# A change to a kernel

A Trainium2 kernel in raw Bass. Each change is traced through the code before it is run; then its result is given, and at the end why.

## The inputs

From the reference program:

~~~python
D_MODEL = 1024
BATCH = 1
SEQ = 256
DEPTH = 1
DEC_BATCH = 8
DEC_SEQ = 1
PAST_LEN = 2048
PAGE_SIZE = 128
N_BRANCH = 4
BR_WIDTH = D_MODEL // 2
N_GROUPS = 4
GROUP_CH = BR_WIDTH // N_GROUPS
CHUNK = 128
CONV_B_WIDTH = 3
POOL_WINDOWS = (2, 4, 8, 16)
POOL_STATE = max(POOL_WINDOWS) - 1
CONF_WIDTH = 31
N_EXPERTS = 64
TOP_K = 8
N_EXPERT_GROUPS = 8
TOPK_GROUPS = 4
D_EXPERT = D_MODEL // 4
D_SHARED = D_EXPERT
ROUTED_SCALE = 2.5
EPS = 1e-6
A_COLS = 2 * BR_WIDTH
B_COLS = 3 * BR_WIDTH
C_COLS = BR_WIDTH
D_COLS = 2 * BR_WIDTH
G_COLS = N_BRANCH * D_MODEL
IN_COLS = A_COLS + B_COLS + C_COLS + D_COLS + G_COLS
IN_SPLITS = (A_COLS, A_COLS + B_COLS, A_COLS + B_COLS + C_COLS, A_COLS + B_COLS + C_COLS + D_COLS)
kernel_name = "hybrid_gated_conv_pool_chunkmlp_moe_decoder_step"
~~~

The reference program's inputs, by name, type and shape:

~~~text
x_prompt: float32 [1, 256, 1024]
x_sample: float32 [8, 1, 1024]
state_conv: float32 [1, 8, 2, 512]
state_pool: float32 [1, 8, 15, 512]
state_conf: float32 [1, 8, 30, 512]
c_prompt: float32 [1, 1024]
c_sample: float32 [8, 1024]
ada_w: float32 [1, 1024, 6144]
ada_b: float32 [1, 6144]
norm1_g: float32 [1, 1024]
norm2_g: float32 [1, 1024]
w_in: float32 [1, 1024, 8192]
sgu_ln_g: float32 [1, 512]
sgu_ln_b: float32 [1, 512]
sgu_w: float32 [1, 4, 128, 128]
sgu_b: float32 [1, 4, 128]
conv_w: float32 [1, 3, 512]
pool_w: float32 [1, 4, 128, 128]
pool_scale: float32 [1, 512]
conf_w: float32 [1, 31, 512]
conf_b: float32 [1, 512]
conf_ln_g: float32 [1, 512]
conf_ln_b: float32 [1, 512]
w_branch: float32 [1, 4, 512, 1024]
w_out: float32 [1, 1024, 1024]
router_w: float32 [1, 1024, 64]
router_bias: float32 [1, 64]
e_gate: float32 [1, 64, 1024, 256]
e_up: float32 [1, 64, 1024, 256]
e_down: float32 [1, 64, 256, 1024]
s_gate: float32 [1, 1024, 256]
s_up: float32 [1, 1024, 256]
s_down: float32 [1, 256, 1024]
final_g: float32 [1024]
~~~

## The kernel

This version passes the check below. Parts that the changes do not touch are left out, as marked.

~~~python
from contextlib import ExitStack
import numpy as np
import concourse.bass as bass
from concourse import mybir
F32 = mybir.dt.float32
F32R = mybir.dt.float32r
I32 = mybir.dt.int32
BF16 = mybir.dt.bfloat16
ALU = mybir.AluOpType
ACT = mybir.ActivationFunctionType
AX = mybir.AxisListType
P = 128
D = 1024
KT = D // P
BR = D // 2
CT = BR // P
SEQ = 256
NS = 8
TOK = SEQ + NS
TILES = [(0, P), (P, P), (2 * P, NS)]
NC_ROWS = NS + 1
HC, HP, HF = 2, 15, 30
NE = 64
NG = 8
TOPG = 4
FE = D // 4
EPS = 1e-6
ROUTED_SCALE = 2.5
BLK = 512
UNIT = BLK // 2
ADA_TILE = 32
ADA_COLS = BLK // 4
RING = 4
NBANK = 8
R_CONFW, R_CONVW, R_CONFB, R_CLNG, R_CLNB, R_PSC, R_N1G, R_ADAB = 0, 31, 34, 35, 36, 37, 38, 40
NPROW = 44
BR_ORDER = (2, 1, 0, 3)
BLOCKS = ([("win", j) for j in (1, 7, 6, 3, 4, 5, 2, 0)]
          + [x for k in BR_ORDER for x in (("win", 8 + 2 * k), ("win", 9 + 2 * k), ("br", k))]
          + [("out", 0), ("out", 1)])
SPLIT = [(kind, j, h) for kind, j in BLOCKS for h in range(2)]
SPLIT_AT = {u: i for i, u in enumerate(SPLIT)}
FIRST_UNIT = SPLIT[0]
K_HALVES = SPLIT[0:2]
FIRST_BRANCH = SPLIT_AT["win", 8 + 2 * BR_ORDER[0], 0]
PER_BRANCH = 6
AHEAD = 4
BEHIND = 3
MIX_JOBS = ((2, 0), (0, 0), (2, 1), (0, 1), (1, 0), (1, 1))
MIX_ORDER = (2, 0, 1)
FINAL_ORDER = (2, 0, 1)
# ... lines 52 to 66 stand in the diff
        elif kind == "win":
            k, half = (j - 8) // 2, (j - 8) % 2
            means = half == 0 and k == BR_ORDER[3]
            out += (["cmean"] if means else []) + [("zg", k, 4 * half + c) for c in range(2)]
            out += (["cvar"] if means else []) + [("zg", k, 4 * half + c) for c in range(2, CT)]
            if half == 0:
                out.append(("ada", 4 + 2 * BR_ORDER.index(k)))
        elif kind == "br":
            n = BR_ORDER.index(j)
            out += [("pr", j, d) for d in range(4)] + [("ada", 5 + 2 * n)] + [("pr", j, d) for d in range(4, KT)]
    for t, j in MIX_JOBS:
        out.append(("mix", t, j))
        if (t, j) == (0, 1):
            out += [("h2T", 2, h) for h in range(2)]
    out += [("h2T", 0, h) for h in range(2)] + ["logit_first"] + [("h2T", MIX_ORDER[-1], h) for h in range(2)]
    out += ["logit", ("shared_gate", 0), "slot", ("shared_up", 0), "order", ("shared_gate", 1), "sort_turn", "sort", ("shared_up", 1), "lists"]
    return out
JOBS = jobs_of_mixer()
JOB = {name: i for i, name in enumerate(JOBS)}
FIRST_BANK = (LIST_BANK - JOB["lists"]) % NBANK
SORT_BANK, LAST_SHARED_BANK = 2, 4
BANK_OF_LATE_JOB = {"sort_turn": SORT_BANK, "sort": SORT_BANK, ("shared_up", 1): LAST_SHARED_BANK}
def banks_of_mixer():
    used = [0] * NBANK
    out = {}
    for name in JOBS:
        b = BANK_OF_LATE_JOB.get(name, (JOB[name] + FIRST_BANK) % NBANK)
        out[name] = b, used[b]
        used[b] += 1
    return out, used
BANK_OF_JOB, USES_OF_BANK = banks_of_mixer()
assert BANK_OF_JOB["order"][0] == SORT_BANK
def bank_of(name):
    return BANK_OF_JOB[name]
def last_job(u, q):
    kind, j, h = u
    if kind == "br":
        return "pr", j, 4 * h + 2 * q + 1
    if kind == "out":
        return "mix", MIX_JOBS[-1][0], j
    if j < 8:
        return "z", j, 2 * h + q
    return "zg", (j - 8) // 2, 4 * (j % 2) + 2 * h + q
BIG = 4096.0
OUTSIDE = 4096.0
CAP = P
ROUNDS = -(-TOK // CAP)
UNROLL = 4
NPARAM = 8
HALF = CAP // 2
QUARTER = CAP // 4
FIXED = 2
GROUPS = NE // UNROLL - 1
LIGHT_GROUPS = 2
FULL_GROUPS = GROUPS - LIGHT_GROUPS
ROWS_OF_JOB = (CAP, QUARTER, HALF, QUARTER)
ROWS_OF_LIGHT_JOB = (QUARTER, HALF, QUARTER, HALF)
ROWS_OF_FIRST_JOB = (CAP, CAP, QUARTER, HALF)
LARGE = FIXED + FULL_GROUPS
OVER_QUARTER = LARGE + FULL_GROUPS + 2 * LIGHT_GROUPS + 1
SHARED_FROM = 3
RANK_SCALE = float(1 << 20)
LAST = NE // UNROLL - 1
SUMS_FROM = SHARED_FROM + 2
SUMMED = LAST - SUMS_FROM
SCATTERED = NE - UNROLL - SUMMED
SUM_STEPS = 12
LAST_ROWS_AT = (0, 0, HALF, QUARTER)
LAST_BANKS = ((5, 6), (0, 1))
SAMPLE_BANK = LIST_BANK
# ... lines 137 to 140 left out
def bass_decoder_step(nc, x_prompt, x_sample, state_conv, state_pool, state_conf, c_prompt, c_sample,
# ... lines 142 to 147 left out
    with ExitStack() as ctx:
# ... lines 149 to 176 left out
        gluP = take(CT * (HF + TOK)).rearrange("p (c t) -> p c t", c=CT)
        zcP = take(CT * (HP + TOK)).rearrange("p (c t) -> p c t", c=CT)
        AT_CGP = used[0]
        cgP = take(CT * (HC + TOK)).rearrange("p (c t) -> p c t", c=CT)
        convH = take(CT * NS * HC).rearrange("p (c s h) -> p c s h", c=CT, h=HC)
        poolH = take(CT * NS * HP).rearrange("p (c s h) -> p c s h", c=CT, h=HP)
        confH = take(CT * NS * HF).rearrange("p (c s h) -> p c s h", c=CT, h=HF)
# ... lines 184 to 192 left out
        AT_LN, AT_SGU = AT_V + 3 * BR, AT_V + 5 * BR
# ... lines 194 to 196 left out
        sgub, poolw, wsT = [mid[:, AT_SGU + n * BR:AT_SGU + (n + 1) * BR].rearrange("p (g q) -> p g q", g=CT) for n in range(3)]
# ... lines 198 to 204 left out
        w00 = sb("w00", [NS, CT])
# ... lines 206 to 233 left out
        wdiag = keys[0:NS, 0, 0:CT * NS].rearrange("p (c s) -> p c s", c=CT)
# ... lines 235 to 253 left out
        hist = mT[:, :, :].rearrange("p k t -> p (k t)")[:, 0:4 * BR].rearrange("p (n c) -> p n c", n=4)
# ... lines 255 to 257 left out
        wsr = bc[:, 0, 0:BR].rearrange("p (g q) -> p g q", g=CT)
# ... lines 259 to 279 left out
        prod = xnf[:, 544:784].rearrange("p (s h) -> p s h", s=NS)
# ... lines 281 to 307 left out
        names = """cnt_ready ld_c ya_ready v_stored row_out rows_spread sh_load ld_mod2 consts tables_zero x2_sq
                   sh_down_load h2_stored up_done down_done shared_done x_xt x_w tokens_in to_token_ready bank3_copied bank4_gated y_high_ready sum_full sum_chain token_step last_sum x_fin x_gated x_added
                   fin_ready out_done pool_chain ld_stage wg_masked states_done w_hi w_lo h2_ready
# ... lines 311 to 318 left out
        S = {n: sem(n) for n in names}
# ... lines 320 to 325 left out
        def await_full(eng, name):
            b, before = bank_of(name)
            eng.wait_ge(bank_full[b], before + 1)
            return psum[:, b, :]
        def free(ins, name):
            return ins.then_inc(bank_free[bank_of(name)[0]], 1)
# ... lines 332 to 419 left out
        def _(sp):
            sp.dma_start(crow[0:NS], c_sample).then_inc(S["ld_c"], 16)
            sp.dma_start(crow[NS:NC_ROWS], c_prompt).then_inc(S["ld_c"], 16)
            def load(dst, src, name):
                sp.dma_start(dst, src).then_inc(S[name], 16)
# ... lines 425 to 427 left out
            def load_parameters():
                load(wsr, sgu_w[0].rearrange("g p q -> p g q"), "ld_stage")
                load(hist[0:NS * HC, 0, :], state_conv[0].rearrange("s h c -> (s h) c"), "ld_stage")
                load(hist[0:NS * HP, 1, :], state_pool[0].rearrange("s h c -> (s h) c"), "ld_stage")
                for a in range(2):
                    load(hist[0:4 * HF, 2 + a, :], state_conf[0, 4 * a:4 * a + 4].rearrange("s h c -> (s h) c"), "ld_stage")
# ... lines 434 to 436 left out
                with nc.allow_non_contiguous_dma(reason="one weight per group"):
                    load(w00[:], sgu_w[0, :, 0, 0:1].rearrange("g a -> a g").to_broadcast([NS, CT]), "ld_param")
# ... lines 439 to 449 left out
            for i, u in enumerate(SPLIT):
# ... lines 451 to 473 left out
            for a, w in enumerate((s_gate, s_up)):
                sp.dma_start(sh_gu[:, :, a, :], w[0].rearrange("(p k) f -> p k f", k=KT)).then_inc(S["sh_load"], 16)
            sp.wait_ge(S["consts"], 2)
            for table in (y_even, y_odd):
                for t0, p, a in ((0, P, 2), (SEQ, NS, 1)):
# ... lines 479 to 530 left out
            def load_added():
                sp.wait_ge(S["x_sc"], 16 * NE * (ROUNDS - 1))
                for t, (t0, n) in enumerate(TILES):
# ... lines 534 to 536 left out
            for m, t in enumerate(FINAL_ORDER):
                t0, n = TILES[t]
                sp.wait_ge(S["fin_ready"], m + 1)
                dst = y_sample[:, 0, :] if t == 2 else y_prompt[0, t0:t0 + n, :]
                sp.dma_start(dst, x_sb[0:n, t, :]).then_inc(S["out_done"], 16)
            sp.wait_ge(S["out_done"], 3 * 16)
        @block.gpsimd
        def _(pool):
# ... lines 545 to 585 left out
            g.memset(gluP[:, :, 0:HF], 0.0)
            g.memset(zcP[:, :, 0:HP], 0.0)
            g.memset(cgP[:, :, 0:HC], 0.0)
# ... lines 589 to 592 left out
            pool.wait_ge(S["ld_stage"], 5 * 16)
            g.affine_select(out=wsr, in_=wsr, compare_op=ALU.is_ge, fill=0.0, base=0,
                            pattern=[[0, CT], [-1, P]], channel_multiplier=1).then_inc(S["wg_masked"], 1)
            with nc.allow_non_contiguous_dma(reason="history rows"):
                g.dma_start(conv_s[0, :, 0:HC - 1, :], state_conv[0, :, 1:HC, :]).then_inc(S["states_done"], 16)
                g.dma_start(pool_s[0, :, 0:HP - 1, :], state_pool[0, :, 1:HP, :]).then_inc(S["states_done"], 16)
                g.dma_start(conf_s[0, :, 0:HF - 1, :], state_conf[0, :, 1:HF, :]).then_inc(S["states_done"], 16)
            def spread(i):
                await_freed(pool, ("ada", 5 + 2 * i))
                if i == 0:
                    await_freed(pool, "wsT")
# ... lines 604 to 607 left out
                g.dma_start(h_table[i:i + 1], mod[NS:NC_ROWS, i * D:(i + 1) * D]).then_inc(S["row_out"], 16)
# ... lines 609 to 614 left out
            for m, t in enumerate(MIX_ORDER):
# ... lines 616 to 685 left out
        def _(pe):
            mm = nc.tensor.matmul
            def claim(name):
                b, before = bank_of(name)
                need(pe, bank_free[b], before)
                return psum[:, b, :]
            def full(ins, name):
                ins.then_inc(bank_full[bank_of(name)[0]], 1)
# ... lines 694 to 704 left out
            def turn(out, src, rows):
                return nc.tensor.transpose(out, src, ident[0:rows, 0:rows])
            pe.wait_ge(S["consts"], 1)
            pe.wait_ge(S["c_silu"], 1)
            out = claim("cT")
            for k in range(KT):
                last = turn(out[:, k * NC_ROWS:(k + 1) * NC_ROWS], crow[:, k * P:(k + 1) * P], NC_ROWS)
            full(last, "cT")
            await_freed(pe, "cT")
            def ada_first(half, pairs):
                if pairs[0] == 0:
                    claim(("ada_first", half))
                out = psum[:, bank_of(("ada_first", half))[0], :]
                for k in range(2 * pairs[0], 2 * pairs[-1] + 2):
# ... lines 719 to 725 left out
                    else:
                        full(last, ("ada_first", half))
            def first_mod_turned(half):
                out = claim(("modT", half))
                for a in range(2):
                    pe.wait_ge(S["first_mod_ready"], 2 * half + a + 1)
                    last = turn(out[:, a * P:(a + 1) * P], first_mod[:, 2 * a + half, :], P)
                full(last, ("modT", half))
            def ada(j):
                pe.wait_ge(ada_full[j % 4], 16 * (j // 4 + 2))
                w = ada_view(j)
                out = claim(("ada", j))
                for k in range(KT):
                    for q in range(4):
                        last = mm(out[q * ADA_TILE:q * ADA_TILE + NC_ROWS, 0:ADA_COLS], cT[:, k, 0:NC_ROWS], w[:, k, q * ADA_COLS:(q + 1) * ADA_COLS],
                                  start=(k == 0), stop=(k == KT - 1), tile_position=(0, q * ADA_TILE))
                full(last, ("ada", j))
            def rows_turned(m):
                out = claim(("hT", m))
                for a in range(2):
                    k = 2 * m + a
                    for t in range(2):
                        last = turn(out[:, a * SEQ + t * P:a * SEQ + (t + 1) * P], xn[:, t, k * P:(k + 1) * P], P)
                full(last, ("hT", m))
            ada_first(0, range(2))
            pe.wait_ge(S["x_norm"], 3)
            for m in range(3):
                rows_turned(m)
            ada_first(0, range(2, 3))
            rows_turned(3)
            out = claim("hT_samples")
            for k in range(KT):
                last = turn(out[:, k * NS:(k + 1) * NS], xn[0:NS, 2, k * P:(k + 1) * P], NS)
            full(last, "hT_samples")
            pe.wait_ge(S["ld_prow"], 9 * 16)
            out = claim("prow0")
            for c in range(CT):
                last = turn(out[:, c * NPROW:(c + 1) * NPROW], prow[:, c * P:(c + 1) * P], NPROW)
            full(last, "prow0")
            ada_first(0, range(3, 4))
            first_mod_turned(0)
            def first_columns(half, cs, ks):
                j = FIRST_UNIT[1]
                w = {c: [x[:, :, (c % 2) * P:(c % 2 + 1) * P] for x in parts("win", j, half, c // 2)] for c in cs}
                if half == 0 and ks[0] == 0:
                    for c in cs:
                        claim(("z", j, c))
                for k in ks:
                    pe.wait_ge(S["h_split"], CT * half + k + 1)
                    for c in cs:
                        last = mm3(psum[:, bank_of(("z", j, c))[0], 0:TOK], [x[:, k, :] for x in w[c]],
                                   [as_r(hT_hi[:, CT * half + k, :]), as_r(hT[:, CT * half + k, :])],
                                   start=(half == k == 0), stop=(half == 1 and k == CT - 1))
                        if half == 1 and k == CT - 1:
                            full(last, ("z", j, c))
                return last
            first_columns(0, (0, 1), range(CT)).then_inc(S["first_half_used"], 1)
            ada_first(1, range(3))
            first_columns(0, (2,), range(CT))
            ada_first(1, range(3, 4))
            first_columns(0, (3,), range(2))
            first_mod_turned(1)
            first_columns(0, (3,), range(2, CT)).then_inc(S["first_half_used"], 1)
            first_columns(1, (0, 1), range(CT))
            first_columns(1, (2, 3), range(CT))
            STATE_AFTER = {("z", 3, 1): ("st_conf", ("z", 6, CT - 1), gluP, SEQ, HF + NS),
                           ("z", 5, 1): ("st_conv", ("z", 4, CT - 1), cgP, SEQ, HC + NS),
                           ("z", 2, 1): ("st_pool", ("z", 5, CT - 1), zcP, SEQ, HP + NS)}
            def columns(j, names, first=0):
                for c, name in enumerate(names, first):
                    if name in STATE_AFTER:
                        state(*STATE_AFTER[name])
                    w = parts("win", j, c // 2, c % 2)
                    out = claim(name)
                    for k in range(KT):
                        last = mm3(out[:, 0:TOK], [x[:, k, :] for x in w], [as_r(hT_hi[:, k, :]), as_r(hT[:, k, :])],
                                   start=(k == 0), stop=(k == KT - 1))
                    full(last, name)
            def state(name, made_of, src, at, n):
                await_freed(pe, made_of)
                out = claim(name)
# ... lines 807 to 826 stand in the diff
                        for c in range(CT):
                            last = turn(out[0:n, c * P:(c + 1) * P], v_cols[:, c, t0:t0 + n], P)
                        full(last, ("vt", t))
            pe.wait_ge(S["v_ready"], 1)
            pe.wait_ge(S["ws_ready"], 1)
            for c in range(CT):
                out = claim(("sg", c))
                for t in range(2):
                    mm(out[:, t * P:(t + 1) * P], v_sb[:, t, c * P:(c + 1) * P], wsT[:, c, :], start=True, stop=True)
                last = mm(out[:, SEQ:TOK], v_sb[0:NS, 2, c * P:(c + 1) * P], wdiag[:, c, :], start=True, stop=True)
                full(last, ("sg", c))
            pe.wait_ge(S["ld_param"], NPARAM * 16)
            pe.wait_ge(S["pooled_ready"], CT)
            for c in range(CT):
                out = claim(("pw", c))
                full(mm(out[:, 0:TOK], poolw[:, c, :], ybr[:, 2, c, :], start=True, stop=True), ("pw", c))
            for n, k in enumerate(BR_ORDER):
                if n == 3:
                    pe.wait_ge(S["dconv_ready"], 1)
                    out = claim("cmean")
                    for c in range(CT):
                        last = mm(out[:, 0:TOK], cmean[:, :], dcv[:, c, :], start=(c == 0), stop=(c == CT - 1))
                    full(last, "cmean")
                columns(8 + 2 * k, [("zg", k, c) for c in range(2)])
                if n == 3:
                    pe.wait_ge(S["sq_ready"], 1)
                    out = claim("cvar")
                    for c in range(CT):
                        last = mm(out[:, 0:TOK], cmean[:, :], tmpT[:, c, :], start=(c == 0), stop=(c == CT - 1))
                    full(last, "cvar")
                columns(8 + 2 * k, [("zg", k, c) for c in range(2, CT)], 2)
                ada(4 + 2 * n)
                columns(9 + 2 * k, [("zg", k, CT + c) for c in range(CT)])
                pe.wait_ge(S["y_split"], n + 1)
                for d in range(KT):
                    if d == CT:
                        ada(5 + 2 * n)
                    w = parts("br", k, d // 4, d // 2 % 2)
                    out = claim(("pr", k, d))
                    at = d % 2 * P
                    for c in range(CT):
                        last = mm3(out[:, 0:TOK], [x[:, c, at:at + P] for x in w], [as_r(y_hi[:, c, :]), as_r(ybr[:, k, c, :])],
                                   start=(c == 0), stop=(c == CT - 1))
                    full(last, ("pr", k, d))
            def turn_h(t):
                t0, n = TILES[t]
                pe.wait_ge(S["h2_ready"], MIX_ORDER.index(t) + 1)
                for h in range(2):
                    out = claim(("h2T", t, h))
                    for k in range(4 * h, 4 * h + 4):
                        last = turn(out[:, (k % 4) * n:(k % 4 + 1) * n], xn[0:n, t, k:D:KT], n)
                    full(last, ("h2T", t, h))
            def mix(t, j, h, ks):
                t0, n = TILES[t]
                w = parts("out", j, h)
                out = psum[0:n, bank_of(("mix", t, j))[0], h * UNIT:(h + 1) * UNIT].rearrange("p (q n) -> p q n", q=2)
                for k in ks:
                    if (t, j, h) == (2, 0, 0):
                        pe.wait_ge(S["m_split"], k + 1)
                    last = mm3(out, [as_r(m_hi[:, k, t0:t0 + n]), as_r(mT[:, k, t0:t0 + n])], [x[:, k] for x in w], start=(k == 0), stop=(k == KT - 1))
                return last
            for t in MIX_ORDER:
                claim(("mix", t, 0))
            for ks in (range(CT), range(CT, KT)):
                for t in MIX_ORDER:
                    mix(t, 0, 0, ks)
            for t, j in MIX_JOBS:
                if j:
                    claim(("mix", t, j))
                    mix(t, j, 0, range(KT))
                full(mix(t, j, 1, range(KT)), ("mix", t, j))
# ... lines 898 to 906 left out
            out = claim("logit_first")
            logits(out, MIX_ORDER[0], range(KT))
            await_freed(pe, ("h2T", MIX_ORDER[1], 1))
            full(logits(out, MIX_ORDER[1], range(KT)), "logit_first")
            turn_h(MIX_ORDER[2])
            out = claim("logit")
# ... lines 913 to 915 left out
            full(last, "logit")
            def shared_product(name, a, j, ks=range(KT)):
                if ks[0] == 0:
                    claim((name, j))
# ... lines 920 to 922 left out
                if ks[-1] == KT - 1:
                    full(last, (name, j))
# ... lines 925 to 927 left out
            out = claim("slot")
# ... lines 929 to 940 left out
            full(last, "slot")
            shared_product("shared_up", 1, 0, range(6, KT))
            def order_of_experts():
                pe.wait_ge(S["sort_rank"], 1)
                out = claim("order")
                full(mm(out[:, 0:NE], expert[:, :], to_job[:, 0, :], start=True, stop=True), "order")
            def turn_for_sort():
                pe.wait_ge(S["sort_in"], 1)
                out = claim("sort_turn")
                for t in range(3):
                    last = turn(out[:, t * P:(t + 1) * P], slot_gate[:, t].rearrange("p a e -> p (a e)"), P)
                full(last, "sort_turn")
            def sort():
                await_freed(pe, "sort_turn")
                out = claim("sort")
                for t in range(3):
                    last = mm(out[:, t * P:(t + 1) * P], slot_gate_T[:, t, :], to_job[:].rearrange("p a e -> p (a e)"), start=True, stop=True)
                full(last, "sort")
# ... lines 959 to 970 left out
            claim("lists")
# ... lines 972 to 991 left out
            def turn_rows(i, j):
# ... lines 993 to 996 left out
                for k in range(KT):
                    last = turn(psum[:, 5 + k // 4, (k % 4) * P:(k % 4 + 1) * P], xg[j][:, k:D:KT], P)
# ... lines 999 to 1019 left out
            def turn_act(i, j):
# ... lines 1021 to 1023 left out
                if rows_used(i, j) == QUARTER:
                    turn(psum[:, 2, 0:P], act[:, j % 2, 0:P], P).then_inc(S["tact_done"], 1)
                    return
                for h in range(2):
                    last = turn(psum[:, 2, h * P:(h + 1) * P], act[:, j % 2, h:FE:2], P)
# ... lines 1029 to 1102 left out
            def last_sums():
# ... lines 1104 to 1108 left out
                for h in range(2):
                    mm(psum[SAMPLE_TILE * h:SAMPLE_TILE * h + NS, SAMPLE_BANK, :], ident[0:NS, 0:NS], fin_y[0:NS, 2, h * BLK:(h + 1) * BLK],
# ... lines 1111 to 1168 left out
            def extra(r, e, n):
# ... lines 1170 to 1175 left out
                for k in range(KT):
                    last = turn(psum[:, 5 + k // 4, (k % 4) * P:(k % 4 + 1) * P], xg[0][:, k:D:KT], P)
# ... lines 1178 to 1184 left out
                for h in range(2):
                    last = turn(psum[:, 2, h * P:(h + 1) * P], act[:, 0, h:FE:2], P)
# ... lines 1187 to 1194 left out
        def _(ac):
# ... lines 1196 to 1200 left out
            def load(dst, src, name):
                ac.dma_start(dst, src).then_inc(S[name], 16)
            F = nc.scalar.activation
            load(x_sb[:, 0:2, :], x_prompt[0].rearrange("(t p) d -> p t d", p=P), "ld_x")
            load(x_sb[0:NS, 2, :], x_sample[:, 0, :], "ld_x")
# ... lines 1206 to 1214 left out
            def row_norm(src_sem, value, done):
                ac.wait_ge(src_sem, value)
                for t, (t0, n) in enumerate(TILES):
# ... lines 1218 to 1246 left out
            for m in range(KT // 2):
                b = await_full(ac, ("hT", m))
                free(F(hT[:, 2 * m:2 * m + 2, 0:SEQ], b[:, :].rearrange("p (a t) -> p a t", a=2), ACT.Copy), ("hT", m))
            b = await_full(ac, "hT_samples")
            free(F(hT[:, :, SEQ:TOK], b[:, 0:KT * NS].rearrange("p (k s) -> p k s", k=KT), ACT.Copy), "hT_samples")
            await_freed(ac, "hT_samples")
            ac.sem_inc(S["h_raw"], 1)
            for half in range(2):
                split_until(2 * half + 1)
                ac.wait_ge(S["g1_ready"], half + 1)
                for k in range(4 * half, 4 * half + 4):
                    await_freed(ac, ("hT", k // 2))
                    F(hT[:, k, 0:SEQ], hT[:, k, 0:SEQ], ACT.Identity, scale=G1[:, k, NS:NC_ROWS], bias=S1[:, k, NS:NC_ROWS]).then_inc(S["h_prompt"], 1)
# ... lines 1260 to 1263 left out
            def z_out(j, func, dst, reader):
                for c in range(CT):
# ... lines 1266 to 1269 left out
                    free(F(dst(c), b[:, 0:TOK], func), ("z", j, c))
                    if c == 0 and j == 3:
                        state_rows("st_conf", st_conf, HF, conf_p, conf_s)
                    if c == 0 and j == 5:
                        state_rows("st_conv", st_conv, HC, conv_p, conv_s)
            def state_rows(name, rows, h, prompt, sample):
                b = await_full(ac, name)
                free(F(rows[0:h + NS, :], b[0:h + NS, :], ACT.Copy), name)
                await_freed(ac, name)
                ac.dma_start(prompt[0, 0], rows[0:h, :]).then_inc(S["st_stored"], 16)
                ac.dma_start(sample[0, :, h - 1, :], rows[h:h + NS, :]).then_inc(S["st_stored"], 16)
# ... lines 1281 to 1291 left out
            ac.dma_start(chunk_v_s[0, :, 0, :], v_sb[0:NS, 2, :]).then_inc(S["v_stored"], 16)
            z_out(5, ACT.Copy, lambda c: zcP[:, c, HP:], None)
            for c in range(CT):
                while_pe_on("win", 2, c // 2, c % 2)
                if c == 1:
                    state_rows("st_pool", st_pool, HP, pool_p, pool_s)
# ... lines 1298 to 1311 left out
            for n, k in enumerate(BR_ORDER):
# ... lines 1313 to 1317 left out
                for d in range(KT):
# ... lines 1319 to 1322 left out
                    free(F(sg[:, d, :], b[:, 0:TOK], ACT.Sigmoid), ("zg", k, d))
                    if n == 3 and d == 1:
                        b = await_full(ac, "cvar")
                        free(F(stat[:, 0, :], b[:, 0:TOK], ACT.Sqrt, bias=epsc[:, 0:1]), "cvar")
# ... lines 1327 to 1337 left out
            def h2_out(t):
                t0, n = TILES[t]
                for h in range(2):
                    b = await_full(ac, ("h2T", t, h))
                    free(F(hT[:, 4 * h:4 * h + 4, t0:t0 + n], b[:, 0:4 * n].rearrange("p (k c) -> p k c", k=4), ACT.Copy), ("h2T", t, h))
            for m, t in enumerate(MIX_ORDER):
# ... lines 1344 to 1350 left out
            def scores(name, tiles):
# ... lines 1352 to 1355 left out
                free(last, name)
# ... lines 1357 to 1359 left out
            def shared_silu(j):
                b = await_full(ac, ("shared_gate", j))
                free(F(sh_silu[:, j, :], b[:, 0:TOK], ACT.Silu), ("shared_gate", j))
# ... lines 1363 to 1404 left out
            def raw_out(j):
                e = UNROLL * LAST + j
                n, a, rows = rows_used(LAST, j), min(j, 1), rows_of_last(j)
# ... lines 1408 to 1410 left out
                if n == QUARTER:
                    for q in range(4):
# ... lines 1413 to 1417 left out
                        last = F(raw_rows[rows, a, q * FE:(q + 1) * FE], psum[q * n:(q + 1) * n, b, at:at + FE], ACT.Copy)
                else:
                    F(raw_rows[rows, a, 0:BLK], psum[CAP - n:CAP, 3, :], ACT.Copy).then_inc(S["bank3_copied"], 1)
                    ac.wait_ge(S["down_done"], 2 * e + 2)
                    ac.wait_ge(S["bank4_gated"], j + 1)
                    last = F(raw_rows[rows, a, BLK:D], psum[0:n, 4, :], ACT.Copy)
# ... lines 1424 to 1458 left out
            for m, t in enumerate(FINAL_ORDER):
# ... lines 1460 to 1464 left out
        def _(ve):
# ... lines 1466 to 1483 left out
            free(V.tensor_copy(cT[:, :, 0:NC_ROWS], b[:, 0:KT * NC_ROWS].rearrange("p (k r) -> p k r", k=KT)), "cT")
# ... lines 1485 to 1502 left out
            def ada_out(j):
# ... lines 1504 to 1507 left out
                free(last, ("ada", j))
            def by_column(row):
                return prm[:, :, row].unsqueeze(2).to_broadcast([P, CT, NC_ROWS])
            def first_mod_out(half):
                if half == 0:
                    b = await_full(ve, "prow0")
                    free(V.tensor_copy(prm[:].rearrange("p c r -> p (c r)"), b[:, 0:CT * NPROW]), "prow0")
# ... lines 1515 to 1521 left out
                free(V.tensor_tensor(shift, b[:, 0], by_column(R_ADAB + half), ALU.add), ("ada_first", half))
                free(V.tensor_tensor(gain, b[:, 1], by_column(R_ADAB + 2 + half), ALU.add), ("modT", half))
# ... lines 1524 to 1529 left out
            def h_samples(k):
                if k == 0:
                    ve.wait_ge(S["h_raw"], 1)
                link(V.tensor_tensor(hT[:, k, SEQ:TOK], hT[:, k, SEQ:TOK], G1[:, k, 0:NS], ALU.mult))
                V.tensor_tensor(hT[:, k, SEQ:TOK], hT[:, k, SEQ:TOK], S1[:, k, 0:NS], ALU.add).then_inc(S["h_ready"], 1)
            ve.wait_ge(S["x_sq"], 1)
            link(V.reciprocal(st[:, :, 2], st[:, :, 1]))
            for t, (t0, n) in enumerate(TILES):
# ... lines 1538 to 1541 left out
                for k in range(CT * half, CT * half + CT):
                    h_samples(k)
                    if k % CT:
                        h_low(k - 1)
                h_low(CT * half + 3)
                lows_until(2 * half + 2)
            def v_stats(t):
                n = TILES[t][1]
                b = await_full(ve, ("vt", t))
                link(V.bn_stats(bns[0:n, t, 0:6], b[0:n, :]))
                return V.bn_aggr(st[0:n, t, 4:6], bns[0:n, t, 0:6])
            def v_scaled(t):
                n = TILES[t][1]
                free(V.tensor_scalar(v_sb[0:n, t, :], psum[0:n, bank_of(("vt", t))[0], :], st[0:n, t, 4:5], st[0:n, t, 7:8], ALU.subtract, ALU.mult), ("vt", t))
            def v_affine(t, a, op):
                n = TILES[t][1]
                return V.tensor_tensor(v_sb[0:n, t, :], v_sb[0:n, t, :], lnv[0:n, a, :], op)
            def sample_conv(c):
                w = prm[:, c, R_CONFW:R_CONFW + HF].unsqueeze(1).to_broadcast([P, NS, HF])
                link(V.tensor_tensor(prod, confH[:, c, :, :], w, ALU.mult))
                link(V.tensor_reduce(dcv[:, c, SEQ:], prod, AX.X, ALU.add))
                link(V.scalar_tensor_tensor(dcv[:, c, SEQ:], gluP[:, c, HF + SEQ:], col(c, R_CONFW + HF), dcv[:, c, SEQ:], ALU.mult, ALU.add))
                mark(V.tensor_scalar(dcv[:, c, SEQ:], dcv[:, c, SEQ:], col(c, R_CONFB), None, ALU.add))
            short = [0] * CT
            def short_taps(h):
                for c in range(CT):
                    w = col(c, R_CONVW + h)
                    past = convH[:, c, :, h] if h < HC else cgP[:, c, HC + SEQ:]
                    if h == 0:
                        V.tensor_scalar(ybr[:, 1, c, 0:SEQ], cgP[:, c, 0:SEQ], w, None, ALU.mult)
                        short[c] = mark(V.tensor_scalar(ybr[:, 1, c, SEQ:], past, w, None, ALU.mult))
                    else:
                        ve.wait_ge(S["dve_chain"], short[c])
                        V.scalar_tensor_tensor(ybr[:, 1, c, 0:SEQ], cgP[:, c, h:h + SEQ], w, ybr[:, 1, c, 0:SEQ], ALU.mult, ALU.add)
                        short[c] = mark(V.scalar_tensor_tensor(ybr[:, 1, c, SEQ:], past, w, ybr[:, 1, c, SEQ:], ALU.mult, ALU.add))
            def pooled(c):
                win = 2 << c
                await_freed(ve, ("z", 5, c))
                src = zcP[:, c, :]
                for r in range(c + 1):
                    d = 1 << r
                    dst = sums[:, r % 2, :]
                    link(V.tensor_tensor(dst[:, 2 * d - 1:HP + SEQ], src[:, 2 * d - 1:HP + SEQ], src[:, d - 1:HP + SEQ - d], ALU.add))
                    src = dst
                own = zcP[:, c, HP:HP + SEQ]
                V.scalar_tensor_tensor(ybr[:, 2, c, win - 1:SEQ], src[:, HP + win - 1:HP + SEQ], 1.0 / win, own[:, win - 1:], ALU.mult, ALU.subtract)
                link(V.tensor_tensor(src[:, HP:HP + win - 1], src[:, HP:HP + win - 1], rc[:, 0:win - 1], ALU.mult))
                V.tensor_tensor(ybr[:, 2, c, 0:win - 1], src[:, HP:HP + win - 1], own[:, 0:win - 1], ALU.subtract)
                new = zcP[:, c, HP + SEQ:]
                part = prod[:, :, 0]
                if win > 2:
                    link(V.tensor_reduce(part, poolH[:, c, :, HP - win + 1:HP], AX.X, ALU.add))
                else:
                    link(V.tensor_copy(part, poolH[:, c, :, HP - 1]))
                link(V.tensor_tensor(part, part, new, ALU.add))
                V.scalar_tensor_tensor(ybr[:, 2, c, SEQ:], part, 1.0 / win, new, ALU.mult, ALU.subtract).then_inc(S["pooled_ready"], 1)
            taps = [0] * CT
            def conf_taps(h):
                for c in range(CT):
                    w = col(c, R_CONFW + h)
                    if h == 0:
                        taps[c] = mark(V.tensor_scalar(dcv[:, c, 0:SEQ], gluP[:, c, 0:SEQ], w, col(c, R_CONFB), ALU.mult, ALU.add))
                    else:
                        ve.wait_ge(S["dve_chain"], taps[c])
                        taps[c] = mark(V.scalar_tensor_tensor(dcv[:, c, 0:SEQ], gluP[:, c, h:h + SEQ], w, dcv[:, c, 0:SEQ], ALU.mult, ALU.add))
            for c in range(CT):
                while_pe_on("win", 1, c // 2, c % 2)
            ve.wait_ge(S["ld_param"], NPARAM * 16)
            for c in range(CT):
                last = V.tensor_scalar(wdiag[:, c, :], ident[0:NS, 0:NS], w00[:, c:c + 1], None, ALU.mult)
# ... lines 1612 to 1625 stand in the diff
            for c in range(CT):
                b = await_full(ve, ("z", 6, c))
# ... lines 1628 to 1638 stand in the diff
                    await_freed(ve, ("vt", c))
                    link(v_affine(c, 0, ALU.mult))
                    last = v_affine(c, 1, ALU.add)
                if c == 2:
                    last.then_inc(S["v_ready"], 1)
            await_freed(ve, ("z", 6, CT - 1))
            for c in range(CT):
                b = await_full(ve, ("z", 4, c))
                await_freed(ve, ("z", 3, c))
                free(V.tensor_tensor(cgP[:, c, HC:], b[:, 0:TOK], tmpT[:, c, :], ALU.mult), ("z", 4, c))
                while_pe_on("win", 4, c // 2, c % 2)
                sample_conv(c)
            await_freed(ve, ("z", 4, CT - 1))
            for c in range(CT):
                while_pe_on("win", 5, c // 2, c % 2)
                if c <= HC:
                    short_taps(c)
            for c in range(CT):
                b = await_full(ve, ("z", 2, c))
                ve.wait_ge(S["dve_chain"], short[c])
                free(V.tensor_tensor(ybr[:, 1, c, :], b[:, 0:TOK], ybr[:, 1, c, :], ALU.mult), ("z", 2, c))
                while_pe_on("win", 2, c // 2, c % 2)
                if c < 2:
                    pooled(c)
            for c in range(CT):
                while_pe_on("win", 0, c // 2, c % 2)
                if c < 2:
                    pooled(2 + c)
            for c in range(CT):
                b = await_full(ve, ("sg", c))
                V.tensor_tensor(ybr[:, 0, c, 0:SEQ].rearrange("p (t q) -> p t q", t=2), b[:, 0:SEQ].rearrange("p (t q) -> p t q", t=2),
                                sgub[:, c:c + 1, :].to_broadcast([P, 2, P]), ALU.add)
                free(V.tensor_scalar(ybr[:, 0, c, SEQ:], b[:, SEQ:TOK], sgub[:, c, 0:1], None, ALU.add), ("sg", c))
                await_freed(ve, ("sg", c))
                await_freed(ve, ("z", 0, c))
                V.tensor_tensor(ybr[:, 0, c, :], ybr[:, 0, c, :], tmpT[:, c, :], ALU.mult).then_inc(S["ya_ready"], 1)
            for c in range(CT):
                b = await_full(ve, ("pw", c))
                free(V.tensor_scalar(ybr[:, 2, c, :], b[:, 0:TOK], col(c, R_PSC), None, ALU.mult), ("pw", c))
            def merged_low(q):
                d = 2 * q
                ve.wait_ge(S["m_hi_ready"], q + 1)
                V.tensor_tensor(as_r(mT[:, d:d + 2, :]), mT[:, d:d + 2, :], as_r(m_hi[:, d:d + 2, :]).bitcast(F32), ALU.subtract).then_inc(S["m_split"], 2)
            next_tap = [0]
            def more_taps(n):
                for h in range(next_tap[0], next_tap[0] + n):
                    conf_taps(h)
                next_tap[0] += n
            for n, k in enumerate(BR_ORDER):
                if n == 3:
                    b = await_full(ve, "cmean")
                    free(V.tensor_tensor(dcv[:, :, :], dcv[:, :, :], b[:, 0:TOK].unsqueeze(1).to_broadcast([P, CT, TOK]), ALU.subtract), "cmean")
                for d in range(KT):
                    while_pe_on("win", 8 + 2 * k + d // 4, d // 2 % 2, d % 2)
                    if n < 3:
                        more_taps(1)
                    if d == (5 if n == 3 else 2):
                        ve.wait_ge(S["y_hi_ready"], n + 1)
                        V.tensor_tensor(as_r(ybr[:, k]), ybr[:, k], as_r(y_hi).bitcast(F32), ALU.subtract).then_inc(S["y_split"], 1)
                    if n == 3 and d == 2:
                        await_freed(ve, "cvar")
                        link(V.reciprocal(stat[:, 1, :], stat[:, 0, :]))
                        V.tensor_tensor(dcv[:, :, :], dcv[:, :, :], stat[:, 1:2, :].to_broadcast([P, CT, TOK]), ALU.mult).then_inc(S["dn_ready"], 1)
                    if d == 3:
                        if n == 0:
                            ve.wait_ge(S["ld_mod2"], 16)
                        ada_out(4 + 2 * n)
                        if n in (1, 2):
                            more_taps(1)
                if n in (1, 2):
# ... lines 1709 to 1712 left out
                for d in range(KT):
# ... lines 1714 to 1716 left out
                    free(V.tensor_tensor(to[:, d, :], b[:, 0:TOK], sg[:, d, :], ALU.mult), ("pr", k, d))
# ... lines 1718 to 1724 left out
                    if n:
                        await_freed(ve, ("pr", k, d))
                        ins = V.tensor_tensor(mT[:, d - 1:d + 1, :], mT[:, d - 1:d + 1, :], sg[:, d - 1:d + 1, :], ALU.add)
# ... lines 1728 to 1735 left out
            assert next_tap[0] == HF + 1
# ... lines 1737 to 1739 left out
            for t, j in MIX_JOBS:
# ... lines 1741 to 1744 left out
                free(V.tensor_tensor(xn[0:n, t, a], b[0:n, :], rows_of(0, t, n, a.start, a.stop), ALU.mult), ("mix", t, j))
# ... lines 1746 to 1809 left out
            def take_counts():
                b = psum[:, bank_of("slot")[0], :]
                V.tensor_reduce(cnt_f[:, 0:1], b[:, 3 * NE:4 * NE], AX.X, ALU.max)
                free(V.scalar_tensor_tensor(keys[:, 0, :], b[:, 3 * NE:4 * NE], float(NE), key_bias[:], ALU.mult, ALU.add), "slot")
# ... lines 1814 to 1849 left out
            def rows_beyond():
                for rows, places in ((HALF, LARGE), (QUARTER, OVER_QUARTER)):
                    link(V.tensor_scalar(keys[:, 1, :], keys[:, 0, :], float(NE * (rows + 1)) - 0.5, None, ALU.is_gt))
# ... lines 1853 to 1886 left out
            def gated_out(j):
                e = UNROLL * LAST + j
                n, a, rows = rows_used(LAST, j), min(j, 1), rows_of_last(j)
                ve.wait_ge(S["down_done"], 2 * e + 2)
                ve.wait_ge(S["scattered"], 16 * (SCATTERED if j else scattered_before(LAST, 0, 1)))
                def gate(c0, c1, p0, bank, at=0):
                    return V.tensor_tensor(y_rows[rows, a, c0:c1], psum[p0:p0 + n, bank, at:at + c1 - c0], bc[p0:p0 + n, 3, c0:c1], ALU.mult)
# ... lines 1894 to 1921 left out
            def rows_to_tokens():
                ve.wait_ge(S["lst_ready"], NE)
                V.tensor_copy(token_of[:, 0:1], idx[:, 0, :])
                for j in range(1, UNROLL):
                    rows = rows_of_last(j)
                    at = rows.start % HALF
                    last = V.tensor_copy(token_of[rows, 1:2], idx[at:at + rows_used(LAST, j), j, :])
# ... lines 1929 to 1952 left out
            def order_out():
                b = await_full(ve, "order")
                free(V.tensor_copy(order_i[:], b[0:1, 0:NE]), "order")
            def sort_back():
                b = await_full(ve, "sort_turn")
                free(V.tensor_copy(slot_gate_T.rearrange("p t c -> p (t c)"), b[:, 0:3 * P]), "sort_turn")
            def sort_out():
# ... lines 1960 to 1962 left out
                free(V.tensor_tensor(rest, b[:, :, 1, :], tab_job[:, :, :, 2], ALU.subtract), "sort")
# ... lines 1964 to 2011 left out
            def shared_act(j):
                b = await_full(ve, ("shared_up", j))
                await_freed(ve, ("shared_gate", j))
                free(V.tensor_tensor(sh_actT[:, j, :], b[:, 0:TOK], sh_silu[:, j, :], ALU.mult), ("shared_up", j))
# ... lines 2016 to 2044 left out
            def shift_smaller():
# ... lines 2046 to 2048 left out
                for a, b, kinds in ((0, LIGHT_GROUPS, ROWS_OF_LIGHT_JOB), (LIGHT_GROUPS, GROUPS, ROWS_OF_JOB)):
                    for j, rows in enumerate(kinds):
                        last = V.tensor_scalar(by_job[:, :, a:b, j], by_job[:, :, a:b, j], float(CAP - rows), None, ALU.add)
# ... lines 2052 to 2068 left out
            def add_extra():
                ve.wait_ge(S["x_fin"], 3 * 16)
                for t, (t0, n) in enumerate(TILES):
# ... lines 2072 to 2077 left out
            for m, t in enumerate(FINAL_ORDER):
# ... lines 2079 to 2094 left out
            for m, t in enumerate(FINAL_ORDER):
# ... lines 2096 to 2104 left out
_OUTS = [(1, SEQ, D), (NS, 1, D), (1, 1, HC, BR), (1, 1, HP, BR), (1, 1, HF, BR),
         (1, NS, HC, BR), (1, NS, HP, BR), (1, NS, HF, BR), (1, NS, 1, BR)]
def kernel(**inputs):
# ... lines 2108 to 2115 left out
    for i, shape in enumerate(_OUTS):
# ... lines 2117 to 2123 left out
~~~

## The check

Each version is built for the chip and then run in the instruction-level simulator with its race detector on. The run must end, and the outputs must be finite and agree with the reference within bounds. A version can fail by a data race, a semaphore race, a deadlock, NaN or inf, wrong values, a read of memory that it has not written, or a refusal by the build. The simulator fills memory that was never written with NaN and refuses most reads of bytes that still belong to an earlier tile.

## Change 1, to the kernel above

~~~diff
--- before.py
+++ after.py
@@ -52,15 +52,16 @@
 X2_AT = {t: MIX_JOBS.index((t, 1)) + 1 for t in MIX_ORDER}
 LIST_BANK = 7
 STATE_BEHIND = {3: ["st_conf"], 5: ["st_conv"], 2: ["st_pool"]}
+PARAMETER_JOBS = ["wsT"] + [("hist", n) for n in range(4)]
 def jobs_of_mixer():
     out = ["cT", ("ada_first", 0)] + [("hT", m) for m in range(KT // 2)] + ["hT_samples", "prow0", ("modT", 0)]
     for kind, j in BLOCKS:
         if kind == "win" and j < 8:
-            out += [("z", j, 0)] + STATE_BEHIND.get(j, []) + [("z", j, c) for c in range(1, CT)]
+            out += [("z", j, 0)] + STATE_BEHIND.get(j, []) + [("z", j, 1)] + (PARAMETER_JOBS if j == 6 else []) + [("z", j, c) for c in range(2, CT)]
             if j == 1:
                 out += [("ada_first", 1), ("modT", 1)]
             if j == 7:
-                out += ["wsT"] + [("hist", n) for n in range(4)] + [("vt", t) for t in range(3)]
+                out += [("vt", t) for t in range(3)]
             if j == 0:
                 out += [("sg", g) for g in range(CT)]
                 out += [("pw", g) for g in range(CT)]
@@ -807,20 +808,24 @@
                 for c in range(CT):
                     last = turn(out[0:n, c * P:(c + 1) * P], src[:, c, at:at + n], P)
                 full(last, name)
+            def parameters_turned():
+                pe.wait_ge(S["wg_masked"], 1)
+                out = claim("wsT")
+                for c in range(CT):
+                    last = turn(out[:, c * P:(c + 1) * P], wsr[:, c, :], P)
+                full(last, "wsT")
+                pe.wait_ge(S["ld_stage"], 5 * 16)
+                for n, rows in enumerate((NS * HC, NS * HP, 4 * HF, 4 * HF)):
+                    out = claim(("hist", n))
+                    for c in range(CT):
+                        last = turn(out[:, c * rows:(c + 1) * rows], hist[0:rows, n, c * P:(c + 1) * P], rows)
+                    full(last, ("hist", n))
             for j in (7, 6, 3, 4, 5, 2, 0):
-                columns(j, [("z", j, c) for c in range(CT)])
+                columns(j, [("z", j, c) for c in range(2)])
+                if j == 6:
+                    parameters_turned()
+                columns(j, [("z", j, c) for c in range(2, CT)], 2)
                 if j == 7:
-                    pe.wait_ge(S["wg_masked"], 1)
-                    out = claim("wsT")
-                    for c in range(CT):
-                        last = turn(out[:, c * P:(c + 1) * P], wsr[:, c, :], P)
-                    full(last, "wsT")
-                    pe.wait_ge(S["ld_stage"], 5 * 16)
-                    for n, rows in enumerate((NS * HC, NS * HP, 4 * HF, 4 * HF)):
-                        out = claim(("hist", n))
-                        for c in range(CT):
-                            last = turn(out[:, c * rows:(c + 1) * rows], hist[0:rows, n, c * P:(c + 1) * P], rows)
-                        full(last, ("hist", n))
                     await_freed(pe, ("z", 1, CT - 1))
                     for t, (t0, n) in enumerate(TILES):
                         out = claim(("vt", t))
@@ -1612,14 +1617,15 @@
             last.then_inc(S["ws_ready"], 1)
             for c in range(CT):
                 while_pe_on("win", 7, c // 2, c % 2)
-            b = await_full(ve, "wsT")
-            free(V.tensor_copy(wsT.rearrange("p g q -> p (g q)"), b[:, :]), "wsT")
-            for n, (dst, rows) in enumerate(((convH.rearrange("p c s h -> p c (s h)"), NS * HC),
-                                             (poolH.rearrange("p c s h -> p c (s h)"), NS * HP),
-                                             (confH[:, :, 0:4, :].rearrange("p c s h -> p c (s h)"), 4 * HF),
-                                             (confH[:, :, 4:8, :].rearrange("p c s h -> p c (s h)"), 4 * HF))):
-                b = await_full(ve, ("hist", n))
-                free(V.tensor_copy(dst, b[:, 0:CT * rows].rearrange("p (c r) -> p c r", c=CT)), ("hist", n))
+            def parameters_out():
+                b = await_full(ve, "wsT")
+                free(V.tensor_copy(wsT.rearrange("p g q -> p (g q)"), b[:, :]), "wsT")
+                for n, (dst, rows) in enumerate(((convH.rearrange("p c s h -> p c (s h)"), NS * HC),
+                                                 (poolH.rearrange("p c s h -> p c (s h)"), NS * HP),
+                                                 (confH[:, :, 0:4, :].rearrange("p c s h -> p c (s h)"), 4 * HF),
+                                                 (confH[:, :, 4:8, :].rearrange("p c s h -> p c (s h)"), 4 * HF))):
+                    b = await_full(ve, ("hist", n))
+                    free(V.tensor_copy(dst, b[:, 0:CT * rows].rearrange("p (c r) -> p c r", c=CT)), ("hist", n))
             for t in range(3):
                 last = v_stats(t)
             last.then_inc(S["v_mean"], 1)
@@ -1628,11 +1634,12 @@
                 await_freed(ve, ("z", 7, c))
                 free(V.tensor_tensor(gluP[:, c, HF:], b[:, 0:TOK], tmpT[:, c, :], ALU.mult), ("z", 6, c))
                 while_pe_on("win", 6, c // 2, c % 2)
-                if c == 2:
+                if c == 1:
                     ve.wait_ge(S["v_std"], 1)
                     link(V.reciprocal(st[:, :, 7], st[:, :, 6]))
                     for t in range(3):
                         last = v_scaled(t)
+                    parameters_out()
             for c in range(CT):
                 while_pe_on("win", 3, c // 2, c % 2)
                 if c < 3:
~~~

### Trace

1. The diff, hunk by hunk.
 - Job table: `PARAMETER_JOBS` (wsT and four hist jobs) moves from behind `("z", 7, 3)` to between `("z", 6, 1)` and `("z", 6, 2)`. This alters the bank and use number of those jobs, the vt jobs and the first two z6 jobs.
 - PE: the transposes of `wsr` and `hist` become `parameters_turned()`. Each `columns` call is split in two, with `parameters_turned()` called between the halves for j == 6.
 - DVE: the copies to `wsT`, `convH`, `poolH` and `confH` become `parameters_out()`.
 - DVE: the `v_std` wait and `v_scaled` move from c == 2 to c == 1, followed by `parameters_out()`.

2. Does the table still match PE order? Indices: cT 0, ada_first0 1, hT 2-5, hT_samples 6, prow0 7, modT0 8, z1 9-12, ada_first1 13, modT1 14, z7 15-18, vt 19-21, z6c0 22, z6c1 23, wsT 24, hist 25-28, z6c2 29, z6c3 30, z3c0 31, st_conf 32, z3c1 33. PE issues z7 c0-c3, the three vt jobs, z6 c0-c1, wsT, hist 0-3, z6 c2-c3, then z3. The orders agree. In the old table z6c2 was also 29 and z3c0 also 31, so `FIRST_BANK`, the special late banks and all later jobs stay put.

3. Is the split of `columns` sound? The second call passes `first=2`, so `enumerate(names, first)` gives c = 2, 3 and `parts("win", j, 1, 0)` then `(…, 1, 1)`. The first call gives c = 0, 1. `STATE_AFTER` keys are `("z", 3, 1)`, `("z", 5, 1)` and `("z", 2, 1)`, all in the first call and each emitted once. For j == 3 the order is z3c0, st_conf, z3c1, as tabled. The function's instruction stream is unchanged for every j except 6.

4. Bank claims, with residue modulo 8 (the constant offset aside). vt0, vt1, vt2 take 3, 4, 5, previously jobs 11, 12, 13 (z1c2, z1c3, ada_first1). All are drained before this phase, and PE waits for `("z", 1, CT - 1)` itself. z6c0 takes 6 after modT1 (14). z6c1 takes 7 after z7c0 (15). wsT takes 0 after z7c1, hist0 takes 1 after z7c2, hist1 takes 2 after z7c3; the z7 jobs are freed by ACT in `z_out`.
 hist2 takes 3 after vt0 (19), hist3 takes 4 after vt1 (20), and z6c2 takes 5 after vt2 (21). z6c3 takes 6 after z6c0 and z3c0 takes 7 after z6c1.

5. Can that be a cycle? PE at hist2 waits for `v_scaled(0)`. DVE reaches it at c == 1, after `await_full(ve, ("z", 6, 1))`. That job is 23, issued before wsT, so it completes. DVE frees z6c1, does its `while_pe_on`, waits for `v_std`, and runs `v_scaled` 0, 1, 2, freeing banks 3, 4, 5. Had this stayed at c == 2, DVE would need z6c2, whose bank waits for vt2; the move to c == 1 removes exactly that cycle.
 Next `parameters_out()` awaits wsT, hist0 and onward. PE has all claims satisfied: hist2 and hist3 wait for vt0 and vt1, already freed ahead of these waits. Then z6c2 goes on vt2's bank. DVE at c == 2 awaits z6c2. No cycle shows between PE and DVE.

6. Does `v_std` come in time? Its chain is vt full, `v_stats`, `v_mean`, ACT square root, `v_std`. vt needs no z6 job, so `v_mean` fires before z6c0 is needed. The ACT lines that post `v_std` are left out (1281 to 1291). If ACT first awaited z3c0, there would be a cycle through z6c2. The old code needed `v_std` before DVE freed z6c3, while tmpT chunk 3 of z3 has to wait for that read, which excludes a place after all of z3. The exact place is not shown, and nothing printed puts it behind z6c2.

7. `while_pe_on("win", 6, 0, 1)` on DVE now precedes work that PE needs at hist2. Its body is left out. Whether any of its waits needs a job at or after z6c2 cannot be read. For c = 1 the call stood at the same point before.

8. Sources. `wsr` is masked and `pe.wait_ge(S["wg_masked"], 1)` moved with the transposes, as did `ld_stage` at 80. `wsr` lies in `bc[:, 0]`; the pool's `spread(0)` has `await_freed(pool, "wsT")`, which follows the job by name and so still guards the overwrite. `hist` lies in `mT`; its printed writers are in the merge after the pr jobs, far behind hist3. z6 results go to `gluP`, another allocation.

9. Does PE read `wsT` before it is written? `ws_ready` is raised by the wdiag instruction and does not cover the copy. The order comes from the bank: `claim("st_conf")` is job 32, residue 0, and waits for wsT (24) to be freed by the copy. PE reads wsT only in the sg jobs, behind that claim.

10. Readers of the history on DVE. `sample_conv` reads `confH` after `await_freed(ve, ("z", 6, CT - 1))`. The z6c3 drain now comes after all hist copies on the same strict FIFO engine. The Trainium skill's VectorE page warns that a read after write on the engine needs a semaphore; the wait on this later DVE instruction, and `("z", 4, CT - 1)` for `convH`, supply it. `poolH` is read later still.

11. The v path. `v_scaled` reads `st[..., 7]` through `link(V.reciprocal(...))` and `st[..., 4]`, from before `v_mean`. `v_affine` retains `await_freed(ve, ("vt", c))`, and `v_ready` is still raised at c == 2 of the z3 loop. The `last` reused there is reassigned by `v_affine` first. vt transposes keep the wait for z1c3 ahead of `v_cols`.

12. PSUM sharing. While DVE reads bank residues 3 to 5, PE writes 6, 7, 0, 1, 2, and enters 3 only after the free. The Trainium skill's PSUM page makes two engines on one bank and quadrant a collision, and every re-entry here sits behind `claim`. Operands are unchanged in shape: hist2 uses 4 × 120 = 480 of 512 columns.

13. Weighing. No fault follows from the printed lines. The riskiest new dependency is hist2, hist3 and z6c2 on the vt banks, closed by `if c == 1:` placing `v_scaled` ahead of `parameters_out()` and ahead of z6c2. The remaining doubt is a deadlock through the unseen ACT order for `v_std`. The forecast is that the version passes.

Verdict before the run: it passes the check (chance of passing: 80 in 100).

### Result

The version passed the check.

## Why change 1 passed

A near version deadlocked:

~~~text
DeadlockException: Deadlock detected!
simulate(): machine quiescent with 25 timeline(s) still parked — deadlock:
  core 0 I-109: parked on SemWait { wait: SyncWait { sync_type: semaphore, id: 107, ant_name: Some("bank_full7"), wait_mode: sem_ge_imm, wait_value: Some(4), wait_reg: None }, receive_overhead_ns: 0 }
  core 0 I-1575: parked on SemWait { wait: SyncWait { sync_type: semaphore, id: 112, ant_name: Some("bank_free4"), wait_mode: sem_ge_imm, wait_value: Some(3), wait_reg: None }, receive_overhead_ns: 29 }
[cut]
~~~

From that version to this one:

~~~diff
--- before.py
+++ after.py
@@ -1636,10 +1636,9 @@
                 while_pe_on("win", 6, c // 2, c % 2)
                 if c == 1:
-                    parameters_out()
-                if c == 2:
                     ve.wait_ge(S["v_std"], 1)
                     link(V.reciprocal(st[:, :, 7], st[:, :, 6]))
                     for t in range(3):
                         last = v_scaled(t)
+                    parameters_out()
             for c in range(CT):
                 while_pe_on("win", 3, c // 2, c % 2)
~~~

The easiest place to break was the reuse of the vt banks. In the new table vt0 is job 19, hist2 27, z6c2 29 and z6c3 30. The `lists` job is 158, so `FIRST_BANK` is (7 - 158) % 8 = 1 and hist2 uses bank 4, after jobs 3, 11 and 19. Its `claim` therefore needs three frees, the third of them from `v_scaled(0)`.

The passing version runs `v_scaled` for all three tiles at `c == 1`, then calls `parameters_out()`. The vt banks are freed before DVE waits for any history job.

The near version called `parameters_out()` at `c == 1` and `v_scaled` only at `c == 2`. DVE then waits in `await_full(ve, ("hist", 2))`, while PE waits in `claim(("hist", 2))` for the free that DVE has yet to give. The message's `bank_free4` with value 3 is exactly that claim. `bank_full7` with value 4 fits job 30, `("z", 6, 3)`, the fourth use of bank 7. It is likely a waiter further down, whose instruction is not printed. The DVE wait itself is not in the uncut text.

The deciding rule comes from the code: `claim` waits for every earlier use of the bank to be freed, and DVE runs its own stream in order.

On a chip. No chip run of this version is shown, and a pass in the simulator leaves that open.

The trace in hindsight. The forecast was right. Step 5 decided it: hist2 waits for `v_scaled(0)`, and `v_scaled` stands ahead of `parameters_out()`. Its counterfactual took the cycle through z6c2; in the near version the cycle closes earlier, at hist2, with DVE inside `parameters_out()`.

Step 8 is false in "its printed writers are in the merge": the SP loads in `load_parameters` also write `hist`, ordered by the `ld_stage` wait of 5 * 16 = 80. Its conclusion stands.

Steps 6 and 7 rested on left-out lines, the place where `v_std` is posted and the body of `while_pe_on`. The pass settles that neither deadlocks in the simulator.

To carry over. When jobs that share rotating PSUM banks are moved, recompute each moved job's previous user of its bank. Then check that the draining engine frees that user before it waits for the moved job.
